# A change to a kernel

A Trainium2 kernel in raw Bass. Each change is traced through the code before it is run; then its result is given, and at the end why.

## The inputs

From the reference program:

~~~python
D_MODEL = 1024
BATCH = 1
SEQ = 512
DEPTH = 1
D_MIX = D_MODEL
RET_HEADS = 4
RET_WIDTH = D_MIX // 2
RET_HEAD_DIM = RET_WIDTH // RET_HEADS
RET_CHUNK = 128
ROPE_BASE = 10000.0
SGU_GROUPS = 4
SGU_WIDTH = D_MIX - RET_WIDTH
SGU_GROUP_DIM = SGU_WIDTH // SGU_GROUPS
SGU_CHUNK = 128
IN_COLS = 4 * RET_WIDTH + 2 * SGU_WIDTH
N_EXPERT_GROUPS = 4
EXPERTS_PER_GROUP = 8
TOP_K = 2
EXPERT_FF = D_MODEL // 4
ROUTER_BIAS_SCALE = 0.01
EPS = 1e-6
kernel_name = 'hybrid_retention_sgu_hmoe_block'
_drawn_inputs = setup_inputs
def setup_inputs(seed: int = 0) -> dict:
    key = jax.random.key(seed)
    ks = jax.random.split(key, 17)
    G, E, F = N_EXPERT_GROUPS, EXPERTS_PER_GROUP, EXPERT_FF
    nrm = jax.random.normal
    return {
        'x': nrm(ks[0], (BATCH, SEQ, D_MODEL), jnp.float32),
        'positions': jnp.broadcast_to(jnp.arange(SEQ, dtype=jnp.int32), (BATCH, SEQ)),
        'norm_mix_gain': 1.0 + 0.02 * nrm(ks[1], (DEPTH, D_MODEL), jnp.float32),
        'w_in': nrm(ks[2], (DEPTH, D_MODEL, IN_COLS), jnp.float32) * D_MODEL ** -0.5,
        'ret_gn_gain': 1.0 + 0.02 * nrm(ks[3], (DEPTH, RET_WIDTH), jnp.float32),
        'sgu_norm_gain': 1.0 + 0.02 * nrm(ks[4], (DEPTH, SGU_WIDTH), jnp.float32),
        'sgu_w': nrm(ks[5], (DEPTH, SGU_GROUPS, SGU_CHUNK, SGU_CHUNK), jnp.float32) * SGU_CHUNK ** -0.5,
        'sgu_b': 1.0 + 0.1 * nrm(ks[6], (DEPTH, SGU_GROUPS, SGU_CHUNK), jnp.float32),
        'w_out': nrm(ks[7], (DEPTH, D_MIX, D_MODEL), jnp.float32) * D_MIX ** -0.5,
        'norm_ffn_gain': 1.0 + 0.02 * nrm(ks[8], (DEPTH, D_MODEL), jnp.float32),
        'w_router_group': nrm(ks[9], (DEPTH, D_MODEL, G), jnp.float32) * D_MODEL ** -0.5,
        'b_router_group': ROUTER_BIAS_SCALE * nrm(ks[10], (DEPTH, G), jnp.float32),
        'w_router_expert': nrm(ks[11], (DEPTH, G, D_MODEL, E), jnp.float32) * D_MODEL ** -0.5,
        'b_router_expert': ROUTER_BIAS_SCALE * nrm(ks[12], (DEPTH, G, E), jnp.float32),
        'w_expert_gate_up': nrm(ks[13], (DEPTH, G, E, D_MODEL, F), jnp.float32) * D_MODEL ** -0.5,
        'w_expert_up': nrm(ks[14], (DEPTH, G, E, D_MODEL, F), jnp.float32) * D_MODEL ** -0.5,
        'w_expert_down': nrm(ks[15], (DEPTH, G, E, F, D_MODEL), jnp.float32) * F ** -0.5,
        'final_norm_gain': 1.0 + 0.02 * nrm(ks[16], (D_MODEL,), jnp.float32),
    }
def setup_inputs(seed=0):
    import zlib
    import numpy as np
    out = dict(_drawn_inputs(seed))
    spreads = {}
    factors = {'ret_gn_gain': 8.933,
     'sgu_norm_gain': 11.403,
     'b_router_group': 11.735,
     'b_router_expert': 18.801,
     'final_norm_gain': 8.176,
     'norm_ffn_gain': 2.748}
    for name, (base, spread) in spreads.items():
        noise = np.random.default_rng([zlib.crc32(name.encode()), seed]).standard_normal(out[name].shape)
        drawn = base * np.exp(spread * noise) if base else spread * noise
        out[name] = __import__('jax').numpy.asarray(drawn.astype(out[name].dtype))
    for name, factor in factors.items():
        out[name] = (out[name] * factor).astype(out[name].dtype)
    return out
~~~

## The kernel

This version passes the check below. Parts that the changes do not touch are left out, as marked.

~~~python
from contextlib import ExitStack
import numpy as np
import concourse.bass as bass
from concourse import mybir
P = 128
F32 = mybir.dt.float32
F32R = mybir.dt.float32r
F16 = mybir.dt.float16
I32 = mybir.dt.int32
U32 = mybir.dt.uint32
ALU = mybir.AluOpType
ACT = mybir.ActivationFunctionType
AX = mybir.AxisListType.X
D = 1024
S = 512
NT = S // P
ND = D // P
H = 4
DH = 128
HALF = DH // 2
R = H * DH
NB_IN = 6
NB = NB_IN + 2
G = 4
EPG = 8
NE = G * EPG
FF = 256
NF = FF // P
TOPK = 2
WIN = 64
RANKS = S
# ... lines 32 to 37 stand in the diff
MAGIC = 1.5 * 2.0 ** 23
PI_BELOW = 3.1415925
TWO_PI = (6.28125, 4059 * 2.0 ** -21, 2 * np.pi - 6.28125 - 4059 * 2.0 ** -21)
RAW = 4
RING = 6
GP = RING // 2
NGROUP = NPAIR // GP
LAST = NPAIR - GP * (NGROUP - 1)
SMALL = 16 * 15
BLOCK_COL = [1, 0, 2, 5, 4, 3]
KB, QB, VB, VSB, UB, GB = range(6)
STEPS = [(b, k) for b in range(NB_IN) for k in range(ND)] + \
        [(NB_IN + c, k) for c in range(2) for k in (4, 5, 6, 7, 0, 1, 2, 3)]
NSTEP = len(STEPS)
# ... lines 52 to 59 stand in the diff
    c[:, C_ID:C_ID + P] = np.eye(P)
    c[:, C_CAUSAL:C_CAUSAL + P] = i[:, None] <= i[None, :]
    gamma = 1.0 - 2.0 ** (-5.0 - np.arange(H))
# ... lines 63 to 68 left out
    h = np.zeros((P, H_N), np.float16)
    h[:, H_BEFORE:H_BEFORE + P] = i[:, None] < i[None, :]
# ... lines 71 to 79 stand in the diff
        self.banks, self.full, self.read, self.order = banks, full, read, {}
    def add(self, item):
        self.order[item] = len(self.order)
# ... lines 83 to 90 left out
    def wait_free(self, eng, item):
        i, before = self.turn(item)
        if before:
            eng.wait_ge(self.read[i], before)
    def wait_full(self, eng, item):
        i, before = self.turn(item)
        eng.wait_ge(self.full[i], before + 1)
    def wait_read(self, eng, item):
        i, before = self.turn(item)
        eng.wait_ge(self.read[i], before + 1)
class Chain:
    def __init__(self, eng, sem):
        self.eng, self.sem, self.n = eng, sem, 0
    def __call__(self, ins):
        ins.then_inc(self.sem, 1)
        self.n += 1
    def settle(self):
        self.eng.wait_ge(self.sem, self.n)
# ... lines 109 to 113 left out
def build(nc, A, out):
    ctx = ExitStack()
    with ctx:
        at = {"next": 0}
        base = (nc.sbuf_base + 63) // 64 * 64
        def place(name, shape, dt, offset):
            return nc.alloc_sbuf_tensor_at("sb_" + name, list(shape), dt, offset=base + offset)
        def sb(name, shape, dt=F32):
            size = int(np.prod(shape[1:])) * (2 if dt == F16 else 4)
            t = place(name, shape, dt, at["next"])
            at["next"] += (size + 31) // 32 * 32
            return t
        def psum(name):
            return ctx.enter_context(nc.psum_tensor("ps_" + name, [P, 512], F32))
        def sem(name):
            return ctx.enter_context(nc.semaphore(name))
        KiB = 1024
        const = sb("const", [P, C_N])
        consth = sb("consth", [P, H_N], F16)
# ... lines 133 to 153 left out
        e2 = sb("e2", [P, NT])
        gden = sb("gden", [P, NT])
        eden = sb("eden", [P, NT])
        gates = sb("gates", [P, TOPK, NT])
# ... lines 158 to 166 left out
        gexp = sb("gexp", [P, NT, G])
        eid = sb("eid", [P, NT, TOPK])
        pairs = sb("pairs", [P, NT, TOPK, NE], F16)
        picked = sb("picked", [P, NT, NE], F16)
        spick = sb("spick", [P, NT, TOPK, NE])
# ... lines 172 to 187 stand in the diff
        wgu = [place(f"wgu{i}", [P, ND, 2, FF], F32, ring + slot_size * i) for i in range(RING)]
        wd = [place(f"wd{i}", [P, NF, D], F32, ring + slot_size * i + 16 * KiB) for i in range(RING)]
        rows = ring + slot_size
# ... lines 191 to 212 left out
        mT_lo = place("mT_lo", [P, ND, S], F32R, rows + 88 * KiB)
        trig = place("trig", [P, 2, NT, HALF], F32, rows + 104 * KiB)
        sg_row = place("sg_row", [P, R], F32, rows + 106 * KiB)
# ... lines 216 to 231 stand in the diff
        s_sgw = sem("sgu_w_loaded")
# ... lines 233 to 261 left out
        s_exp = sem("softmax_exponentials_made")
        s_pick = sem("pairs_picked")
        s_crowd = sem("crowding_known")
        s_hot = sem("place_one_hots_made")
# ... lines 266 to 272 stand in the diff
        s_auxr = [sem(f"aux_bank_read{i}") for i in range(2)]
# ... lines 274 to 277 left out
        s_gu = sem("gate_up_done")
        s_silu = sem("silu_made")
        s_act = sem("activation_made")
# ... lines 281 to 289 stand in the diff
        g_ids = sem("general_row_numbers_summed")
        g_rowof = sem("general_row_numbers_made")
        g_xs = sem("general_rows_gathered")
        g_tr = sem("general_halves_transposed")
# ... lines 294 to 296 left out
        g_act = sem("general_activation_made")
# ... lines 298 to 308 stand in the diff
        c_act = sem("scalar_own_results")
# ... lines 310 to 342 left out
        before = consth[:, H_BEFORE:H_BEFORE + P]
# ... lines 344 to 354 left out
        def at_least(eng, sem, i, mul, add):
            if isinstance(i, int):
                if mul * i + add > 0:
                    eng.wait_ge(sem, mul * i + add)
            else:
                eng.wait_ge(sem, i * mul + add)
# ... lines 361 to 365 left out
        def comes(r, q):
            return not isinstance(r, int) or GP * r + q < NPAIR
        def if_crowded(eng):
            eng.wait_ge(s_crowd, 1)
# ... lines 370 to 376 stand in the diff
                main.wait_full(eng, (STEPS[g][0], NT - 1))
            else:
                eng.wait_ge(s_step, g + 1 - g // ND)
        def tokens(t):
            return slice(t * P, (t + 1) * P)
# ... lines 382 to 384 left out
        def _(sp):
            for t in range(NT):
                sp.dma_start(x[:, t, :], A["x"][0, tokens(t), :]).then_inc(s_x[t], 16)
            def gate(slot, e, sem):
                sp.dma_start(wgu[slot][:, :, 0, :], one(w_gate, e)).then_inc(sem, 16)
            def up(slot, e, sem):
                sp.dma_start(wgu[slot][:, :, 1, :], one(w_up, e)).then_inc(sem, 16)
            def gate_up(slot, e, sem):
                gate(slot, e, sem)
                up(slot, e, sem)
            def down(slot, e, sem):
                sp.dma_start(wd[slot][:], one(w_down, e)).then_inc(sem, 16)
            for g, (b, k) in enumerate(STEPS):
                if g >= RAW:
                    sp.wait_ge(s_whi, g - RAW + 1)
                    sp.wait_ge(s_wlo, g - RAW + 1)
                if b < NB_IN:
                    src = A["w_in"][0, tokens(k), BLOCK_COL[b] * R:(BLOCK_COL[b] + 1) * R]
                else:
                    src = A["w_out"][0, tokens(k), (b - NB_IN) * R:(b - NB_IN + 1) * R]
                sp.dma_start(w_raw[:, g % RAW, :], src).then_inc(s_raw[g % RAW], 16)
# ... lines 406 to 408 left out
                if g == 57:
                    aux.wait_read(sp, ("mT", NT - 2, 0))
                    aux.wait_read(sp, ("mT", NT - 1, 0))
# ... lines 412 to 421 left out
            main.wait_full(sp, (NB - 1, NT - 1))
            gate_up(4, 4, s_wgu[2])
            for t in range(NT):
# ... lines 425 to 431 stand in the diff
                down(slot, slot, s_wd[slot // 2])
# ... lines 433 to 445 left out
            sp.wait_ge(s_down, NPAIR)
            with if_crowded(sp):
                gate_up(0, 0, g_w)
                down(0, 0, g_w)
                with sp.Fori(1, NE) as e:
# ... lines 451 to 462 stand in the diff
            sp.wait_ge(s_stored, 16 * NT)
        @block.scalar
        def _(act):
            small = [0]
            def load(dst, src, slow=False):
                act.dma_start(dst, src, allow_slow_non_contiguous=slow).then_inc(s_small, 16)
# ... lines 469 to 586 left out
            act.activation(gexp[:], gsub[:], ACT.Exp).then_inc(s_exp, 1)
            act.wait_ge(s_arg, 2)
            act.activation(e2[:], esub[:], ACT.Exp).then_inc(s_exp, 1)
# ... lines 590 to 616 stand in the diff
        @block.gpsimd
        def _(pool):
            own = Chain(pool, c_pool)
            pool.wait_ge(s_const, 16)
            pool.wait_ge(s_small, SMALL)
            for n in range(2 * NT):
# ... lines 623 to 627 left out
                pool.tensor_tensor(dst[:, t], rot[:, n % 2, 0], spread(const[:, decay:decay + H], DH),
                                   ALU.mult).then_inc(s_rot, 1)
            for t in range(NT):
                main.wait_read(pool, (VSB, t))
                pool.tensor_tensor(vsq[:, t], vsrow4[:, t], vsrow4[:, t], ALU.mult).then_inc(s_vsq, 1)
# ... lines 633 to 636 left out
            for n in range(NT):
                pool.wait_ge(s_on, n + 1)
# ... lines 639 to 686 stand in the diff
            def rstd(kind, t, sds):
                dve.wait_ge(s_sd, sds)
                return dve.reciprocal(stat[:, 3 * kind + 2, t], stat[:, 3 * kind + 1, t])
            def rstd_of(kind, t):
                return stat[:, 3 * kind + 2, t:t + 1]
            def w_low(g):
# ... lines 693 to 695 left out
                if b < NB_IN:
                    ins = dve.scalar_tensor_tensor(dst, raw, gmix[:, k:k + 1], high.bitcast(F32),
                                                   ALU.mult, ALU.subtract)
                else:
                    ins = dve.tensor_tensor(dst, raw, high.bitcast(F32), ALU.subtract)
                ins.then_inc(s_wlo, 1)
            made = [0]
            def transposed_low(name, hi, lo, t, half):
# ... lines 704 to 706 left out
                at = (slice(None), half_rows(half), tokens(t))
# ... lines 708 to 742 left out
            own.settle()
            dve.tensor_scalar(ang[:, 0], ang[:, 0], PI_BELOW, -PI_BELOW, ALU.min, ALU.max
# ... lines 745 to 750 stand in the diff
                if n >= 2:
                    dve.wait_ge(s_rot, n - 1)
                ps = main.bank((b, t))[:, :].rearrange("p (x c) -> p x c", c=HALF)
                row = main.bank((b, t))[:, :].rearrange("p (h two c) -> p h two c", two=2, c=HALF)
# ... lines 755 to 762 left out
            def mask(n):
                aux.wait_full(dve, ("scores", n))
                dve.tensor_tensor(scT[:, n % 2], heads(aux.bank(("scores", n))), along(causal, H),
                                  ALU.mult).then_inc(aux.done(("scores", n)), 1)
# ... lines 767 to 775 left out
            def variance(n):
# ... lines 777 to 780 left out
                for h in range(H):
                    ins = dve.bn_aggr(gnaggr[:, n, h, :], gnstat[:, n, h, :])
# ... lines 783 to 894 left out
            dve.tensor_tensor(picked[:], pairs[:, :, 0], pairs[:, :, 1], ALU.add
                              ).then_inc(s_pick, 1)
# ... lines 897 to 902 stand in the diff
            total = main.bank(ranks)[:, NT * NE:(NT + 1) * NE]
            own(dve.tensor_tensor(spick[:], pairs[:], rank.unsqueeze(2).broadcast_to([P, NT, TOPK, NE]),
# ... lines 905 to 908 left out
            def one_hots(width, src, sem):
                for t in range(NT):
                    for pick in range(TOPK):
                        ins = dve.tensor_scalar(onehot[:, pick, t, 0:width],
                                                consth[:, H_PLACE:H_PLACE + width],
                                                src[:, t, pick:pick + 1], None, ALU.is_equal)
                ins.then_inc(sem, 1)
            def hot(r, q):
                first = isinstance(r, int) and GP * r + q == 0
                at_least(dve, s_moved, r, GP, q)
                at_least(dve, s_ids, r, GP, q)
                src = place_of if first else place_on
                one_hots(P, src, s_hot)
# ... lines 922 to 948 stand in the diff
                                  spread(gffn_s[:, half_rows(half)], width), ALU.mult).then_inc(sem, 1)
# ... lines 950 to 958 left out
            def transposed_acts(r, q):
# ... lines 960 to 985 stand in the diff
                    dve.wait_ge(g_hot, n + 1)
# ... lines 987 to 994 stand in the diff
                    dve.wait_ge(g_silu, n + 1)
                    dve.tensor_tensor(acts[0:WIN, :], silu_g[0:WIN, :], gate_up_bank[0:WIN, FF:2 * FF],
                                      ALU.mult).then_inc(g_act, 1)
                    dve.wait_ge(g_at, n + 1)
# ... lines 999 to 1006 stand in the diff
                own.settle()
# ... lines 1008 to 1022 stand in the diff
                for i, chunk in enumerate(chunks):
                    ins = pe.transpose(aux.bank(item)[:, i * P:(i + 1) * P], chunk, ident)
                ins.then_inc(aux.filled(item), 1)
# ... lines 1026 to 1028 left out
            def head_products(item, left, right):
                for h in range(H):
                    ins = pe.matmul(aux.bank(item)[:, h * P:(h + 1) * P], left(h), right(h),
                                    start=True, stop=True)
                ins.then_inc(aux.filled(item), 1)
            def do(item):
# ... lines 1035 to 1045 left out
                elif name in ("kT", "qT"):
                    t, = at
                    src, b = (krow, 0) if name == "kT" else (qrow, 1)
# ... lines 1049 to 1105 left out
                elif name == "ranks":
# ... lines 1107 to 1114 left out
                    for c in range(NT):
                        ins = pe.matmul(main.bank(item)[:, NT * NE:(NT + 1) * NE], ones,
                                        picked[:, c, :], start=(c == 0), stop=(c == NT - 1))
                    ins.then_inc(main.filled(item), 1)
            def step(g):
# ... lines 1120 to 1123 left out
                for t in range(NT):
                    if g == NB_IN * ND or g == NB_IN * ND + 4:
                        aux.wait_read(pe, ("mT", t, int(g == NB_IN * ND)))
# ... lines 1127 to 1132 left out
                    ins = pe.matmul(dst, low[:, k, tokens(t)], w_hi[:, slot, :],
                                    start=False, stop=last)
                    if last:
                        ins.then_inc(main.filled((b, t)), 1)
                    elif t == NT - 1:
                        ins.then_inc(s_step, 1)
# ... lines 1139 to 1146 left out
                while todo and todo[0][0] == g:
                    do(todo.pop(0)[1])
# ... lines 1149 to 1172 stand in the diff
                    ins = pe.transpose(act_bank[:, j * P:(j + 1) * P], cols[:, j, :], ident)
                ins.then_inc(sem, 1)
            def down(slots):
                for c in range(2):
                    for f in range(NF):
                        for i, slot in enumerate(slots):
                            half = slice(i * WIN, (i + 1) * WIN)
                            ins = pe.matmul(down_bank[c][half, :], actT[:, f, half],
                                            wd[slot][:, f, c * R:(c + 1) * R],
                                            start=(f == 0), stop=(f == NF - 1))
# ... lines 1183 to 1230 stand in the diff
                        pe.wait_ge(g_act, n + 1)
# ... lines 1232 to 1239 stand in the diff
    nc = bacc.Bacc("TRN2", target_bir_lowering=False, num_devices=1)
    wide, half = constants()
    arrays = {"in_" + n: np.ascontiguousarray(inputs[n]) for n in INPUTS}
    arrays["in_constants"], arrays["in_constants_half"] = wide, half
    A = {n[3:]: nc.dram_tensor(n, a.shape, mybir.dt.from_np(a.dtype), kind="ExternalInput").ap()
# ... lines 1245 to 1249 left out
~~~

## The check

Each version is built for the chip and then run in the instruction-level simulator with its race detector on. The run must end, and the outputs must be finite and agree with the reference within bounds. A version can fail by a data race, a semaphore race, a deadlock, NaN or inf, wrong values, a read of memory that it has not written, or a refusal by the build. The simulator fills memory that was never written with NaN and refuses most reads of bytes that still belong to an earlier tile.

## Change 1, to the kernel above

~~~diff
--- before.py
+++ after.py
@@ -32,6 +32,8 @@
 NWIN = RANKS // WIN
 UNUSED = 2048
 NPAIR = NE // 2
+GATE_STEP = 2.0 ** 11
+SUMS = 2 * NT
 EPS = 1e-6
 ROPE_BASE = 10000.0
 NEG = -3.0e38
@@ -52,8 +54,8 @@
 C_ID, C_CAUSAL = 0, 128
 C_QD, C_KD, C_CD, C_FREQ, C_I32, C_EPS = 256, 260, 264, 268, 332, 364
 C_N = 368
-H_BEFORE, H_ONES, H_PLACE, H_BASE, H_ROW = 0, 128, 256, 384, 416
-H_N = H_ROW + TOPK * NT * 2
+H_BEFORE, H_ONES, H_PLACE, H_BASE, H_TOKEN, H_NUMBER = 0, 128, 256, 384, 416, 420
+H_N = H_NUMBER + S
 def constants():
     c = np.zeros((P, C_N), np.float32)
     i = np.arange(P, dtype=np.float64)
@@ -71,9 +73,8 @@
     h[:, H_ONES:H_ONES + P] = 1.0
     h[:, H_PLACE:H_PLACE + P] = np.arange(P) % WIN + RANKS * (np.arange(P) // WIN)
     h[:, H_BASE:H_BASE + NE] = np.arange(NE) * (RANKS // P)
-    row = h[:, H_ROW:].reshape(P, TOPK, NT, 2)
-    row[...] = (i[:, None] + P * np.arange(NT) - UNUSED)[:, None, :, None]
-    row[:, 1, :, 1] += S
+    h[:, H_TOKEN:H_TOKEN + NT] = i[:, None] + P * np.arange(NT) - UNUSED
+    h[:, H_NUMBER:H_NUMBER + S] = np.arange(S)
     return c, h
 class Banks:
     def __init__(self, banks, full, read):
@@ -172,16 +173,27 @@
         place_of = sb("place_of", [P, NT, TOPK])
         place_on = sb("place_on", [P, NT, TOPK])
         onehot = sb("onehot", [P, TOPK, NT, P], F16)
-        row_of = sb("row_of", [P, GP, 2], I32)
+        values = sb("values", [P, TOPK, NT, 4], F16)
+        rest = sb("rest", [P, TOPK, NT])
+        scaled = sb("scaled", [P, 2, TOPK, NT])
+        row_of = sb("row_of", [P, GP, 1], I32)
+        summed = sb("summed", [P, GP, 4])
+        token_of = sb("token_of", [P, GP])
+        gate_rest = sb("gate_rest", [P, GP])
+        gate_of = sb("gate_of", [P, GP])
+        used = sb("used", [P, NT, TOPK])
+        spread_to = place("spread_to", [P, S], F32R, at["next"])
+        at["next"] += 2 * KiB
         x = sb("x", [P, NT, D])
         arena = at["next"]
         w_raw = place("w_raw", [P, RAW, R], F32, arena)
         w_hi = place("w_hi", [P, RAW, R], F32R, arena + 8 * KiB)
         w_lo = place("w_lo", [P, RAW, R], F32R, arena + 16 * KiB)
-        xs = place("xs", [P, D], F32, arena)
+        xs = [place(f"xs{i}", [P, D], F32, arena + at_kib * KiB) for i, at_kib in enumerate((0, 20, 16))]
         hx = place("hx", [P, NT, D], F32, arena + 4 * KiB)
         xsT = place("xsT", [P, ND, P], F32, arena + 4 * KiB)
-        ysb = place("ysb", [P, D], F32, arena + 8 * KiB)
+        y_hi = place("y_hi", [P, D], F32R, arena + 8 * KiB)
+        y_lo = place("y_lo", [P, D], F32R, arena + 12 * KiB)
         at["next"] = arena + 24 * KiB
         ring = at["next"]
         slot_size = 24 * KiB
@@ -216,16 +228,14 @@
         gn_row = place("gn_row", [P, R], F32, rows + 108 * KiB)
         wT = place("wT", [P, G, P], F32, rows + 110 * KiB)
         kvt = place("kvt", [P, H, DH], F32, rows + 112 * KiB)
-        gy = place("gy", [P, NT, TOPK, D], F32, ring)
-        outrow = place("outrow", [P, NT, D], F32, ring + 32 * KiB)
-        junk2 = place("junk2", [P, D], F32, ring + 48 * KiB)
+        outrow = place("outrow", [P, NT, D], F32, ring)
+        junk2 = place("junk2", [P, D], F32, ring + 16 * KiB)
         at["next"] = ring + RING * slot_size
         assert base + at["next"] <= nc.sbuf_usable_end, (base + at["next"], nc.sbuf_usable_end)
         orow_flat = orow[:].rearrange("p t h d -> p t (h d)")
         vsrow4 = vsrow[:].rearrange("p t (g c) -> p t g c", g=G)
         bk = [psum(f"bank{i}") for i in range(8)]
         hx_rows = nc.dram_tensor("hx_rows", [S, D], F32).ap()
-        y_rows = nc.dram_tensor("y_rows", [TOPK * S, D], F32).ap()
         s_x = [sem(f"x_loaded{t}") for t in range(NT)]
         s_const = sem("constants_loaded")
         s_small = sem("small_inputs_loaded")
@@ -266,7 +276,7 @@
         s_moved = sem("places_moved_on")
         s_ids = sem("row_numbers_summed")
         s_rowof = sem("row_numbers_made")
-        s_xs = sem("window_rows_gathered")
+        s_xs = [sem(f"window_rows_gathered{q}") for q in range(GP)]
         s_tr = sem("window_halves_transposed")
         s_xsT = sem("window_halves_ready")
         s_auxf = [sem(f"aux_bank_full{i}") for i in range(2)]
@@ -281,9 +291,14 @@
         s_at = sem("activation_transposed")
         s_actT = sem("transposed_activation_ready")
         s_down = sem("down_done")
-        s_yl = sem("expert_rows_left_half_made")
-        s_yr = sem("expert_rows_right_half_made")
-        s_yout = sem("expert_rows_stored")
+        s_summed = sem("place_values_read")
+        s_gpart = sem("place_gate_rests_made")
+        s_slotv = sem("place_gates_made")
+        s_yhi = sem("gated_high_made")
+        s_ylo = sem("gated_low_made")
+        s_spread = sem("spreading_one_hots_made")
+        s_sum = sem("token_sums_done")
+        s_added = sem("token_sums_added")
         g_w = sem("general_weights_loaded")
         g_hot = sem("general_one_hots_made")
         g_moved = sem("general_places_moved_on")
@@ -298,11 +313,15 @@
         g_at = sem("general_activation_transposed")
         g_actT = sem("general_transposed_activation_ready")
         g_down = sem("general_down_done")
-        g_yl = sem("general_rows_left_half_made")
-        g_yr = sem("general_rows_right_half_made")
-        g_yout = sem("general_rows_stored")
-        s_gy = [sem(f"pair_rows_loaded{i}") for i in range(NT)]
-        s_x2 = sem("experts_added")
+        g_summed = sem("general_place_values_read")
+        g_gpart = sem("general_place_gate_rests_made")
+        g_slotv = sem("general_place_gates_made")
+        g_yhi = sem("general_gated_high_made")
+        g_ylo = sem("general_gated_low_made")
+        g_spread = sem("general_spreading_one_hots_made")
+        g_sum = sem("general_token_sums_done")
+        g_added = sem("general_token_sums_added")
+        g_prep = sem("general_preparation_steps")
         s_out = sem("rows_finished")
         s_turn = sem("indirect_queue_turn")
         s_stored = sem("output_stored")
@@ -370,7 +389,9 @@
             return eng.If(eng.value_load(crowded[0:1, 0:1], min_val=0, max_val=1) >= 1)
         gate_up_bank, act_bank = bk[0], bk[1]
         down_bank = [bk[2], bk[3]]
-        ids_bank = bk[4]
+        ids_bank = bk[1]
+        NUMBERS = NF * P
+        sum_bank = [bk[4], bk[5]]
         half_bank = [bk[6], bk[7]]
         def wait_step(eng, g):
             if g % ND == ND - 1:
@@ -425,7 +446,7 @@
                 sp.wait_ge(s_hx, t + 1)
                 sp.dma_start(hx_rows[tokens(t), :], hx[:, t, :]).then_inc(s_hxout, 16)
             down(4, 4, s_wd[2])
-            sp.wait_ge(s_xs, 16)
+            sp.wait_ge(s_xs[0], 16)
             main.wait_full(sp, ("logits",))
             for slot in (3, 5):
                 gate_up(slot, slot, s_wgu[slot // 2])
@@ -451,12 +472,6 @@
                     sp.wait_ge(g_down, e * NWIN)
                     gate_up(0, e, g_w)
                     down(0, e, g_w)
-            sp.wait_ge(s_yout, 16 * NPAIR)
-            with if_crowded(sp):
-                sp.wait_ge(g_yout, 16 * NE * NWIN)
-            for t in range(NT):
-                sp.dma_start(gy[:, t], y_rows[:, :].rearrange("(k t p) d -> t p k d", k=TOPK, p=P)[t]
-                             ).then_inc(s_gy[t], 16)
             for t in range(NT):
                 sp.wait_ge(s_out, t + 1)
                 sp.dma_start(out[0, tokens(t), :], outrow[:, t, :]).then_inc(s_stored, 16)
@@ -590,27 +605,29 @@
             def silu(r, q):
                 at_least(act, s_gu, r, GP, q + 1)
                 act.activation(silu_g[:], gate_up_bank[:, 0:FF], ACT.Silu).then_inc(s_silu, 1)
-            def y_left(r, q):
+            def gated_high(r, q):
                 at_least(act, s_down, r, GP, q + 1)
-                at_least(act, s_yout, r, 16 * GP, 16 * q)
-                act.activation(ysb[:, 0:R], down_bank[0][:, :], ACT.Copy).then_inc(s_yl, 1)
+                for c in range(2):
+                    act.activation(y_hi[:, c * R:(c + 1) * R], down_bank[c][:, :], ACT.Copy,
+                                   scale=gate_of[:, q % GP:q % GP + 1]).then_inc(s_yhi, 1)
             def group(r, pairs):
                 for q in range(pairs):
                     silu(r, q)
-                    y_left(r, q)
+                    at_least(act, s_slotv, r, GP, q + 1)
+                    gated_high(r, q)
             group_loop(act, group)
             with if_crowded(act):
-                act.wait_ge(s_yout, 16 * NPAIR)
                 with act.Fori(0, NE * NWIN) as n:
                     act.wait_ge(g_gu, n + 1)
                     act.activation(silu_g[0:WIN, :], gate_up_bank[0:WIN, 0:FF], ACT.Silu
                                    ).then_inc(g_silu, 1)
                     act.wait_ge(g_down, n + 1)
-                    act.activation(ysb[0:WIN, 0:R], down_bank[0][0:WIN, :], ACT.Copy
-                                   ).then_inc(g_yl, 1)
-                    act.wait_ge(g_yout, n * 16 + 16)
-            for t in range(NT):
-                act.wait_ge(s_x2, t + 1)
+                    for c in range(2):
+                        act.activation(y_hi[0:WIN, c * R:(c + 1) * R], down_bank[c][0:WIN, :], ACT.Copy,
+                                       scale=gate_of[0:WIN, 0:1]).then_inc(g_yhi, 1)
+                act.wait_ge(g_added, 2 * NT * NE * NWIN)
+            for t in range(NT):
+                act.wait_ge(s_added, 2 * NT * (NPAIR - 1) + 2 * (t + 1))
                 sum_squares(t, 2, junk2[:])
                 act.wait_ge(s_ss, NT + t + 1)
                 deviation(2, slice(t, t + 1), stat[:, 6, t:t + 1], eps)
@@ -639,48 +656,36 @@
                 pool.tensor_tensor(orow_flat[:, n, :], orow_flat[:, n, :], gn_row[:], ALU.mult
                                    ).then_inc(s_og, 1)
             main.wait_full(pool, (NB - 1, NT - 1))
-            own(pool.memset(xs[:], 0.0))
+            own(pool.memset(xs[0][:], 0.0))
+            own(pool.memset(xs[1][:], 0.0))
             def gather(dst, rows, sem):
                 pool.indirect_dma_start(
                     out=dst, out_offset=None, in_=hx_rows[:, :],
                     in_offset=bass.IndirectOffsetOnAxis(ap=rows, axis=0),
                     bounds_check=S - 1, oob_is_err=False).then_inc(sem, 16)
-            def scatter(src, rows, sem):
-                pool.indirect_dma_start(
-                    out=y_rows[:, :], out_offset=bass.IndirectOffsetOnAxis(ap=rows, axis=0),
-                    in_=src, in_offset=None,
-                    bounds_check=TOPK * S - 1, oob_is_err=False).then_inc(sem, 16)
             def gather_pair(r, q):
                 at_least(pool, s_rowof, r, GP, q + 1)
-                at_least(pool, s_tr, r, 2 * GP, 2 * q)
+                at_least(pool, s_tr, r, 2 * GP, 2 * (q - GP + 1))
                 pool.sem_inc(s_turn, 1)
-                gather(xs[:], row_of[:, q % GP, 0:1], s_xs)
-            def scatter_pair(r, q):
-                at_least(pool, s_yl, r, GP, q + 1)
-                at_least(pool, s_yr, r, GP, q + 1)
-                pool.sem_inc(s_turn, 1)
-                scatter(ysb[:], row_of[:, q % GP, 1:2], s_yout)
+                gather(xs[q % GP][:], row_of[:, q % GP, :], s_xs[q % GP])
             pool.wait_ge(s_hxout, 16 * NT)
             own.settle()
             gather_pair(0, 0)
             gather_pair(0, 1)
+            own(pool.memset(xs[2][:], 0.0))
+            own.settle()
             def group(r, pairs):
                 for q in range(pairs):
                     if comes(r, q + 2):
                         gather_pair(r, q + 2)
-                    scatter_pair(r, q)
             group_loop(pool, group)
             with if_crowded(pool):
-                pool.wait_ge(s_yout, 16 * NPAIR)
+                pool.wait_ge(s_added, 2 * NT * NPAIR)
                 with pool.Fori(0, NE * NWIN) as n:
                     pool.wait_ge(g_rowof, n + 1)
                     pool.sem_inc(s_turn, 1)
-                    gather(xs[0:WIN, :], row_of[0:WIN, 0, 0:1], g_xs)
-                    pool.wait_ge(g_yl, n + 1)
-                    pool.wait_ge(g_yr, n + 1)
-                    pool.sem_inc(s_turn, 1)
-                    scatter(ysb[0:WIN, :], row_of[0:WIN, 0, 1:2], g_yout)
-                    pool.wait_ge(g_yout, n * 16 + 16)
+                    gather(xs[0][0:WIN, :], row_of[0:WIN, 0, :], g_xs)
+                pool.wait_ge(g_xs, 16 * NE * NWIN)
         @block.vector
         def _(dve):
             own = Chain(dve, c_dve)
@@ -745,6 +750,8 @@
                               ).then_inc(s_ang, 1)
             dve.tensor_tensor(wrt[:], wrt[:], spread(gffn[:], NE + G), ALU.mult).then_inc(s_wrt, 1)
             own(dve.memset(logit[:, :, NE + G:], NEG))
+            for pick in range(TOPK):
+                own(dve.tensor_copy(values[:, pick, :, 0], consth[:, H_TOKEN:H_TOKEN + NT]))
             def rotate(b, t):
                 n = NT * b + t
                 main.wait_full(dve, (b, t))
@@ -897,6 +904,27 @@
             dve.tensor_tensor(gsub[:], glog[:, :, 0:G], spread(gtop[:, :, 0], G), ALU.subtract
                               ).then_inc(s_arg, 1)
             dve.tensor_tensor(esub[:], etop[:, :, 1], etop[:, :, 0], ALU.subtract).then_inc(s_arg, 1)
+            dve.wait_ge(s_exp, 2)
+            own(dve.tensor_reduce(gden[:], gexp[:], AX, ALU.add))
+            own(dve.tensor_scalar(eden[:], e2[:], 1.0, None, ALU.add))
+            own.settle()
+            own(dve.tensor_tensor(eden[:], eden[:], gden[:], ALU.mult))
+            own.settle()
+            own(dve.reciprocal(gates[:, 0, :], eden[:]))
+            own.settle()
+            own(dve.tensor_tensor(gates[:, 1, :], gates[:, 0, :], e2[:], ALU.mult))
+            own.settle()
+            own(dve.tensor_copy(values[:, :, :, 1], gates[:]))
+            own.settle()
+            own(dve.tensor_tensor(rest[:], gates[:], values[:, :, :, 1], ALU.subtract))
+            own.settle()
+            own(dve.tensor_scalar(scaled[:, 0], rest[:], GATE_STEP, None, ALU.mult))
+            own.settle()
+            own(dve.tensor_copy(values[:, :, :, 2], scaled[:, 0]))
+            own.settle()
+            own(dve.tensor_tensor(scaled[:, 1], scaled[:, 0], values[:, :, :, 2], ALU.subtract))
+            own.settle()
+            own(dve.tensor_scalar(values[:, :, :, 3], scaled[:, 1], GATE_STEP, None, ALU.mult))
             ranks = ("ranks",)
             main.wait_full(dve, ranks)
             rank = main.bank(ranks)[:, 0:NT * NE].rearrange("p (t e) -> p t e", t=NT)
@@ -922,27 +950,34 @@
                 at_least(dve, s_hot, r, GP, q + 1)
                 dve.tensor_scalar(place_on[:], src[:], -2.0 * RANKS, None, ALU.add
                                   ).then_inc(s_moved, 1)
-            def row_numbers(r, q):
+            def numbers(i, wait, width, row, read, part, gate):
+                got = ids_bank[0:width, NUMBERS:NUMBERS + 4]
+                dve.tensor_scalar(row_of[0:width, i, :], got[:, 0:1], float(UNUSED), None, ALU.add
+                                  ).then_inc(row, 1)
+                dve.tensor_copy(summed[0:width, i, :], got).then_inc(read, 1)
+                wait(read)
+                dve.tensor_scalar(token_of[0:width, i:i + 1], summed[0:width, i, 0:1], float(UNUSED),
+                                  None, ALU.add)
+                dve.scalar_tensor_tensor(gate_rest[0:width, i:i + 1], summed[0:width, i, 3:4],
+                                         1 / GATE_STEP, summed[0:width, i, 2:3], ALU.mult, ALU.add
+                                         ).then_inc(part, 1)
+                wait(part)
+                dve.scalar_tensor_tensor(gate_of[0:width, i:i + 1], gate_rest[0:width, i:i + 1],
+                                         1 / GATE_STEP, summed[0:width, i, 1:2], ALU.mult, ALU.add
+                                         ).then_inc(gate, 1)
+            def pair_numbers(r, q):
                 at_least(dve, s_ids, r, GP, q + 1)
-                at_least(dve, s_yout, r, 16 * GP, 16 * (q - GP + 1))
-                dve.tensor_scalar(row_of[:, q % GP, :], ids_bank[:, 0:2], float(UNUSED), None, ALU.add
-                                  ).then_inc(s_rowof, 1)
+                at_least(dve, s_ylo, r, 2 * GP, 2 * (q - GP + 1))
+                numbers(q % GP, lambda sem: at_least(dve, sem, r, GP, q + 1), P,
+                        s_rowof, s_summed, s_gpart, s_slotv)
             hot(0, 0)
-            row_numbers(0, 0)
+            pair_numbers(0, 0)
             hot(0, 1)
-            row_numbers(0, 1)
+            pair_numbers(0, 1)
+            hot(0, 2)
             own(dve.tensor_reduce(most[:], total, AX, ALU.max))
             own.settle()
             dve.tensor_scalar(crowded[:], most[:], float(WIN), None, ALU.is_gt).then_inc(s_crowd, 1)
-            dve.wait_ge(s_exp, 2)
-            own(dve.tensor_reduce(gden[:], gexp[:], AX, ALU.add))
-            own(dve.tensor_scalar(eden[:], e2[:], 1.0, None, ALU.add))
-            own.settle()
-            own(dve.tensor_tensor(eden[:], eden[:], gden[:], ALU.mult))
-            own.settle()
-            own(dve.reciprocal(gates[:, 0, :], eden[:]))
-            own.settle()
-            own(dve.tensor_tensor(gates[:, 1, :], gates[:, 0, :], e2[:], ALU.mult))
             def gained(half, width, sem):
                 ps = half_bank[half][:, 0:4 * P].rearrange("p (k w) -> p k w", k=4)[:, :, 0:width]
                 dve.tensor_tensor(xsT[:, half_rows(half), 0:width], ps,
@@ -960,26 +995,56 @@
                 at_least(dve, s_at, r, GP, q + 1)
                 dve.tensor_copy(actT[:], act_bank[:, 0:NF * P].rearrange("p (j w) -> p j w", j=NF)
                                 ).then_inc(s_actT, 1)
-            def y_right(r, q):
-                at_least(dve, s_down, r, GP, q + 1)
-                at_least(dve, s_yout, r, 16 * GP, 16 * q)
-                dve.tensor_copy(ysb[:, R:D], down_bank[1][:, :]).then_inc(s_yr, 1)
+            def spreading(i, width, sem):
+                dve.tensor_scalar(spread_to[0:width, :], consth[0:width, H_NUMBER:H_NUMBER + S],
+                                  token_of[0:width, i:i + 1], None, ALU.is_equal).then_inc(sem, 1)
+            def gated_low(c, i, width, sem):
+                half = slice(c * R, (c + 1) * R)
+                dve.scalar_tensor_tensor(y_lo[0:width, half], down_bank[c][0:width, :],
+                                         gate_of[0:width, i:i + 1], y_hi[0:width, half].bitcast(F32),
+                                         ALU.mult, ALU.subtract).then_inc(sem, 1)
+            def gate_pair(r, q):
+                at_least(dve, s_sum, r, SUMS * GP, SUMS * q)
+                spreading(q % GP, P, s_spread)
+                for c in range(2):
+                    at_least(dve, s_yhi, r, 2 * GP, 2 * q + c + 1)
+                    gated_low(c, q % GP, P, s_ylo)
+            def add(i, sem):
+                t, c = divmod(i, 2)
+                to = x[:, t, c * R:(c + 1) * R]
+                dve.tensor_tensor(to, sum_bank[i % 2][:, :], to, ALU.add).then_inc(sem, 1)
+            def add_pair(r, q):
+                for i in range(SUMS):
+                    at_least(dve, s_sum, r, SUMS * GP, SUMS * q + i + 1)
+                    add(i, s_added)
             def group(r, pairs):
                 for q in range(pairs):
                     if comes(r, q + 2):
-                        hot(r, q + 2)
+                        pair_numbers(r, q + 2)
+                    if not isinstance(r, int) or r + q:
+                        add_pair(r, q - 1)
                     multiply(r, q)
-                    if comes(r, q + 2):
-                        row_numbers(r, q + 2)
                     transposed_acts(r, q)
                     if comes(r, q + 1):
                         gained_pair(r, q + 1)
-                    y_right(r, q)
+                    if comes(r, q + 3):
+                        hot(r, q + 3)
+                    gate_pair(r, q)
             gained_pair(0, 0)
             group_loop(dve, group)
+            add_pair(NGROUP - 1, LAST - 1)
             with if_crowded(dve):
-                dve.wait_ge(s_yout, 16 * NPAIR)
-                dve.tensor_copy(place_on[:], place_of[:]).then_inc(g_moved, 1)
+                prep = Chain(dve, g_prep)
+                dve.wait_ge(s_added, SUMS * NPAIR)
+                prep(dve.scalar_tensor_tensor(used[:], eid[:], -float(RANKS), place_of[:],
+                                              ALU.mult, ALU.add))
+                prep.settle()
+                prep(dve.tensor_scalar(used[:], used[:], float(WIN), None, ALU.is_ge))
+                prep(dve.tensor_scalar(place_on[:], place_of[:], 1.0, None, ALU.add))
+                prep.settle()
+                prep(dve.tensor_tensor(place_on[:], place_on[:], used[:], ALU.mult))
+                prep.settle()
+                dve.tensor_scalar(place_on[:], place_on[:], -1.0, None, ALU.add).then_inc(g_moved, 1)
                 with dve.Fori(0, NE * NWIN) as n:
                     dve.wait_ge(g_moved, n + 1)
                     one_hots(WIN, place_on, g_hot)
@@ -987,8 +1052,9 @@
                     dve.tensor_scalar(place_on[:], place_on[:], -float(WIN), None, ALU.add
                                       ).then_inc(g_moved, 1)
                     dve.wait_ge(g_ids, n + 1)
-                    dve.tensor_scalar(row_of[0:WIN, 0, :], ids_bank[0:WIN, 0:2], float(UNUSED), None,
-                                      ALU.add).then_inc(g_rowof, 1)
+                    numbers(0, lambda sem: dve.wait_ge(sem, n + 1), WIN, g_rowof, g_summed, g_gpart,
+                            g_slotv)
+                    spreading(0, WIN, g_spread)
                     for half in range(2):
                         dve.wait_ge(g_tr, n * 2 + (half + 1))
                         gained(half, WIN, g_xsT)
@@ -999,8 +1065,12 @@
                     dve.tensor_copy(actT[:], act_bank[:, 0:NF * P].rearrange("p (j w) -> p j w", j=NF)
                                     ).then_inc(g_actT, 1)
                     dve.wait_ge(g_down, n + 1)
-                    dve.tensor_copy(ysb[0:WIN, R:D], down_bank[1][0:WIN, :]).then_inc(g_yr, 1)
-                    dve.wait_ge(g_yout, n * 16 + 16)
+                    for c in range(2):
+                        dve.wait_ge(g_yhi, n * 2 + (c + 1))
+                        gated_low(c, 0, WIN, g_ylo)
+                    for i in range(SUMS):
+                        dve.wait_ge(g_sum, n * SUMS + (i + 1))
+                        add(i, g_added)
             dve.wait_ge(s_gain, 16)
             def finish(t):
                 own(rstd(2, slice(t, t + 1), 2 + NT + t))
@@ -1008,15 +1078,7 @@
                 dve.scalar_tensor_tensor(outrow[:, t, :], x[:, t, :], rstd_of(2, t), gain_row[:],
                                          ALU.mult, ALU.mult).then_inc(s_out, 1)
             for t in range(NT):
-                dve.wait_ge(s_gy[t], 16)
-                own(dve.scalar_tensor_tensor(x[:, t, :], gy[:, t, 0, :], gates[:, 0, t:t + 1],
-                                             x[:, t, :], ALU.mult, ALU.add))
-                own.settle()
-                dve.scalar_tensor_tensor(x[:, t, :], gy[:, t, 1, :], gates[:, 1, t:t + 1], x[:, t, :],
-                                         ALU.mult, ALU.add).then_inc(s_x2, 1)
-                if t:
-                    finish(t - 1)
-            finish(NT - 1)
+                finish(t)
         @block.tensor
         def _(pe):
             def transposes(item, chunks, last=None):
@@ -1149,24 +1211,33 @@
             def row_sums(width, sem):
                 for pick in range(TOPK):
                     for t in range(NT):
-                        c = H_ROW + 2 * (NT * pick + t)
-                        ins = pe.matmul(ids_bank[0:width, 0:2], onehot[:, pick, t, 0:width],
-                                        consth[:, c:c + 2], start=(pick + t == 0),
+                        ins = pe.matmul(ids_bank[0:width, NUMBERS:NUMBERS + 4],
+                                        onehot[:, pick, t, 0:width], values[:, pick, t, :],
+                                        start=(pick + t == 0),
                                         stop=(pick == TOPK - 1 and t == NT - 1))
                 ins.then_inc(sem, 1)
-            def window_halves(sem):
+            def window_halves(xs, sem):
                 for half in range(2):
                     for i, cols in enumerate(every_kth(xs, half)):
                         ins = pe.transpose(half_bank[half][:, i * P:(i + 1) * P], cols, ident)
                     ins.then_inc(sem, 1)
-            def gate_up(slots):
+            def gate_up(slots, between=lambda k: None):
                 for k in range(ND):
                     for i, slot in enumerate(slots):
                         half = slice(i * WIN, (i + 1) * WIN)
                         ins = pe.matmul(gate_up_bank[half, :], xsT[:, k, half],
                                         wgu[slot][:, k].rearrange("p w f -> p (w f)"),
                                         start=(k == 0), stop=(k == ND - 1))
+                    if k < ND - 1:
+                        between(k)
                 return ins
+            def token_sums(i, width, sem):
+                t, c = divmod(i, 2)
+                for y in (y_hi, y_lo):
+                    ins = pe.matmul(sum_bank[i % 2][:, :], spread_to[0:width, tokens(t)],
+                                    y[0:width, c * R:(c + 1) * R], start=(y is y_hi),
+                                    stop=(y is y_lo))
+                ins.then_inc(sem, 1)
             def transposed_acts(sem):
                 cols = acts[:].rearrange("p (q j) -> p j q", j=NF)
                 for j in range(NF):
@@ -1183,48 +1254,57 @@
                 return ins
             def pair_rows(r, q):
                 at_least(pe, s_hot, r, GP, q + 1)
-                at_least(pe, s_rowof, r, GP, q)
+                at_least(pe, s_summed, r, GP, q)
                 row_sums(P, s_ids)
+            def pair_sum(r, q, i):
+                at_least(pe, s_spread, r, GP, q + 1)
+                at_least(pe, s_ylo, r, 2 * GP, 2 * q + 2)
+                at_least(pe, s_added, r, SUMS * GP, SUMS * q + i - 1)
+                token_sums(i, P, s_sum)
             def pair_halves(r, q):
-                at_least(pe, s_xs, r, 16 * GP, 16 * (q + 1))
+                at_least(pe, s_xs[q % GP], r, 16, 16 * (q // GP + 1))
                 at_least(pe, s_xsT, r, 2 * GP, 2 * q)
-                window_halves(s_tr)
+                window_halves(xs[q % GP], s_tr)
             def pair_gate_up(r, q):
                 at_least(pe, s_xsT, r, 2 * GP, 2 * q + 2)
                 at_least(pe, s_act, r, GP, q)
                 at_least(pe, s_wgu[q % GP], r, 64, 64 * (q // GP + 1))
-                gate_up((2 * q % RING, 2 * q % RING + 1)).then_inc(s_gu, 1)
+                def between(k):
+                    if k >= 3 and (not isinstance(r, int) or r + q):
+                        for i in (2 * (k - 3), 2 * (k - 3) + 1):
+                            pair_sum(r, q - 1, i)
+                gate_up((2 * q % RING, 2 * q % RING + 1), between).then_inc(s_gu, 1)
             def pair_down(r, q):
                 at_least(pe, s_act, r, GP, q + 1)
                 transposed_acts(s_at)
                 at_least(pe, s_wd[q % GP], r, 32, 32 * (q // GP + 1))
                 at_least(pe, s_actT, r, GP, q + 1)
-                at_least(pe, s_yl, r, GP, q)
-                at_least(pe, s_yr, r, GP, q)
+                at_least(pe, s_ylo, r, 2 * GP, 2 * q)
                 down((2 * q % RING, 2 * q % RING + 1)).then_inc(s_down, 1)
             def group(r, pairs):
                 for q in range(pairs):
+                    if comes(r, q + 2):
+                        pair_rows(r, q + 2)
                     pair_gate_up(r, q)
                     if comes(r, q + 1):
                         pair_halves(r, q + 1)
-                    if comes(r, q + 2):
-                        pair_rows(r, q + 2)
                     pair_down(r, q)
             pair_rows(0, 0)
             pair_rows(0, 1)
             pair_halves(0, 0)
             pe.wait_ge(s_crowd, 1)
             group_loop(pe, group)
+            for i in range(SUMS):
+                pair_sum(NGROUP - 1, LAST - 1, i)
             with if_crowded(pe):
-                pe.wait_ge(s_yl, NPAIR)
-                pe.wait_ge(s_yr, NPAIR)
+                pe.wait_ge(s_added, SUMS * NPAIR)
                 with pe.Fori(0, NE) as e:
                     with pe.Fori(0, NWIN) as w:
                         n = e * NWIN + w
                         pe.wait_ge(g_hot, n + 1)
                         row_sums(WIN, g_ids)
                         pe.wait_ge(g_xs, n * 16 + 16)
-                        window_halves(g_tr)
+                        window_halves(xs[0], g_tr)
                         pe.wait_ge(g_xsT, n * 2 + 2)
                         pe.wait_ge(g_w, e * 48 + 48)
                         gate_up((0,)).then_inc(g_gu, 1)
@@ -1232,8 +1312,13 @@
                         transposed_acts(g_at)
                         pe.wait_ge(g_actT, n + 1)
                         down((0,)).then_inc(g_down, 1)
-                        pe.wait_ge(g_yl, n + 1)
-                        pe.wait_ge(g_yr, n + 1)
+                        pe.wait_ge(g_spread, n + 1)
+                        pe.wait_ge(g_ylo, n * 2 + 2)
+                        for i in range(SUMS):
+                            if i >= 2:
+                                pe.wait_ge(g_added, n * SUMS + (i - 1))
+                            token_sums(i, WIN, g_sum)
+                        pe.wait_ge(g_added, n * SUMS + SUMS)
 def kernel(**inputs):
     from concourse import bacc
     from concourse.bass_utils import run_bass_kernel_spmd
~~~

### Trace

1. The diff, in order.
 - Constants: `GATE_STEP`, `SUMS = 8`; `consth` grows from 432 to 932 columns (`H_TOKEN`, `H_NUMBER`).
 - Allocation: `values`, `rest`, `scaled`, `summed`, `token_of`, `gate_rest`, `gate_of`, `used`, `spread_to` are new. `xs` becomes three buffers at arena +0, +20 and +16 KiB. `y_hi`/`y_lo` sit at +8/+12 KiB, `outrow` and `junk2` move to ring +0/+16 KiB, and `gy` and `y_rows` go.
 - Semaphores: three `s_xs`, a new family for sums and gates, the `y` stores removed.
 - Banks: `ids_bank = bk[1]` columns 256..259, sums in `bk[4]`, `bk[5]`.
 - ACT: gated high part. Pool: no scatter, gathers in rotation. DVE: gates earlier, place values, low part, adds into `x`. PE: row sums of four columns, sums between gate/up steps.

2. Group count: NPAIR = 16, GP = 3, NGROUP = 5, LAST = 16 - 12 = 4. The last group has pairs 12..15, and pair 15 uses slot 15 % 3 = 0. The indexing `q % GP` and `q // GP` handles q = 3: `s_xs[0]` must reach 16·4 + 16·2 = 96, the sixth gather on it (pairs 0,3,6,9,12,15). The counts agree.

3. Does the arena overlap? `hx` covers +4..20 KiB, so `xs[0]` (0..4) and `xs[1]` (20..24) are outside it, while `xs[2]` (16..20) lies on `hx[:, 3]`. The first two memsets follow `main.wait_full(pool, (NB - 1, NT - 1))`, after the last read of `w_lo`. The memset of `xs[2]` follows `s_hxout >= 64` and, through `gather_pair(0, 1)`, `s_rowof >= 2`. That lies behind the ranks, and so behind the logits. `own.settle()` follows it before any gather there.

4. Are stale rows harmful? Unused places have a token sum of 0, so `row_of` is 2048 and the gather skips them. `xs` then holds zeros or old finite rows; the gate is 0 and token 2048 matches no number 0..511. The row contributes finite zero.

5. `values`: column 0 is token - 2048, from -2048 to -1537, exact in fp16. Columns 1..3 split the gate with steps of 2^11, each dependent line separated by `own.settle()`. Column 3 has no settle right after it, but PE waits for `s_hot`, raised by a later DVE instruction; the same queue is FIFO per the Trainium skill's TensorE page. Each place has one (token, pick), so the eight-matmul sum returns the parts. The gates now need `s_exp >= 2` earlier. Both `s_arg` increments precede that wait, so no cycle appears.

6. `numbers`: `summed` is read after `wait(read)`, `gate_rest` after `wait(part)`. `token_of` has no increment of its own, but precedes the `part` instruction, whose completion is awaited before `spreading`. Slot reuse for q waits for `s_ylo >= 2(q-2)`, both halves of pair q-3. ACT's read of `gate_of` and the gather's read of `row_of` came before those.

7. Does `bk[1]` collide, since number sums and act transposes share it? For middle q, PE runs rows(q+2), gate/up(q), halves(q+1), down(q). Before rows(q+2), down(q-1) waited for `s_actT`, so DVE's copy of the transposes is done. DVE reads numbers(q+2) before `multiply(q)`, which raises `s_act`; PE's next transposes wait for that. `start` clears bits of the whole bank, as the Trainium skill's PSUM page states, but neither group is open across the other. At startup `s_summed` orders rows 0, 1 and 2. Main bank rotation is left out; the printed order of accesses shows no conflict.

8. Do PE and DVE lock? Group q: PE rows(q+2) needs `s_hot >= q+3`, made by hot(q+2) at the end of DVE's group q-1 (hot 0..2 before the loop). DVE numbers(q+2) needs those sums. PE then enters gate/up and at k = 3..6 issues sums 0..7 of pair q-1, needing `s_spread >= q` and `s_ylo >= 2q`, both from gate_pair(q-1). DVE runs add_pair(q-1) next, before waiting on pair q's activation. Sum i waits for `s_added >= 8(q-1)+i-1`: i = 0 needs add 6 of the earlier pair, i = 1 add 7, i = 2 add 0 of this pair. Those are exactly the readers of its bank. Everything advances. For q = 0 the guard skips sums; after the loop pair 15's sums and adds are issued on both sides.

9. Reuse of `y_hi`: ACT writes for q after `s_down >= q+1`; sums of q-1 stand before down(q) in PE order. `y_lo` and `spread_to`: DVE waits for `s_sum >= 8q`. `down_bank`: PE waits for `s_ylo >= 2q`. DVE reads bank c only after `s_yhi >= 2q+c+1`, so ACT is done with that bank by then.

10. Adds into `x`: the same half-tile is rewritten one pair later. That add waits for a sum whose PE wait covered the earlier add, so the same-engine read-after-write has a semaphore. ACT's final squares wait for 8·15 + 2(t+1), exactly tile t's two halves. `finish` comes after `s_sd`.

11. `outrow` lies on `wgu[0]` and `junk2` on `wd[0]`, both last read by pair 15. The final adds follow its sums, which follow its down product; both are free.

12. Gather order: gather q+2 waits for `s_tr >= 2q`, so its `xs` slot (pair q-1) has been transposed, and only one gather is in flight per semaphore.

13. General branch: `used` keeps ranks of 64 or more, others become -1 and only decrease, so no token is added twice. DVE's `g_xsT` increments follow `gate_of`, so ACT through `g_gu` sees it. PE ends each trip with `g_added >= 8n+8`. The drawn router makes an expert above 64 of 512·2/32 = 32 expected rows unlikely.

14. Operands: F32R matmul operands are written as F32R; two-tensor DVE operations take one PSUM tensor; the gate scale is a `[P, 1]` fp32 pointer, which ACTIVATE allows. Space grows by about 3.4 KiB: 1000 bytes in `consth`, 2048 in `spread_to`, the rest small. Much of the fixed allocation is left out, so the total cannot be formed.

15. No failure was reached. The riskiest new access is the shared `bk[1]`; it closes with `at_least(pe, s_summed, r, GP, q)` and the `s_act`/`s_actT` waits. The remaining doubt is the unseen space total and bank rotation. The forecast is a pass.

Verdict before the run: it passes the check (chance of passing: 80 in 100).

### Result

The version passed the check.

## Why change 1 passed

A near version failed with a semaphore race:

~~~text
SemaphoreRace: SP (I-371) waits for semaphore $146 window_rows_gathered >= 16, which can be met by Pool (I-1159) (incremented it to 16) and also by Pool (I-1164) (incremented it to 32): on hardware the wait may pass after either.
~~~

From that version to this one:

~~~diff
--- before.py
+++ after.py
@@ -277,5 +277,5 @@
         s_ids = sem("row_numbers_summed")
         s_rowof = sem("row_numbers_made")
-        s_xs = sem("window_rows_gathered")
+        s_xs = [sem(f"window_rows_gathered{q}") for q in range(GP)]
         s_tr = sem("window_halves_transposed")
         s_xsT = sem("window_halves_ready")
@@ -447,5 +447,5 @@
                 sp.dma_start(hx_rows[tokens(t), :], hx[:, t, :]).then_inc(s_hxout, 16)
             down(4, 4, s_wd[2])
-            sp.wait_ge(s_xs, 16)
+            sp.wait_ge(s_xs[0], 16)
             main.wait_full(sp, ("logits",))
             for slot in (3, 5):
@@ -668,5 +668,5 @@
                 at_least(pool, s_tr, r, 2 * GP, 2 * (q - GP + 1))
                 pool.sem_inc(s_turn, 1)
-                gather(xs[q % GP][:], row_of[:, q % GP, :], s_xs)
+                gather(xs[q % GP][:], row_of[:, q % GP, :], s_xs[q % GP])
             pool.wait_ge(s_hxout, 16 * NT)
             own.settle()
@@ -1263,5 +1263,5 @@
                 token_sums(i, P, s_sum)
             def pair_halves(r, q):
-                at_least(pe, s_xs, r, 16 * GP, 16 * (q + 1))
+                at_least(pe, s_xs[q % GP], r, 16, 16 * (q // GP + 1))
                 at_least(pe, s_xsT, r, 2 * GP, 2 * q)
                 window_halves(xs[q % GP], s_tr)
~~~

The change lets gathers overlap. `gather_pair` now waits for `2 * (q - GP + 1)` on `s_tr`, which is -4 for pair 0, -2 for pair 1 and 0 for pair 2, so none of the first three itself waits on `s_tr`. The kernel before the change asked for `2 * q`: pair 1's gather needed both halves of pair 0 transposed, and that followed PE's wait for gather 0.

With one `s_xs`, `sp.wait_ge(s_xs, 16)` could then be met by increments of either gather, and the message says so: Pool I-1159 brings it to 16, I-1164 to 32. Likely these are gathers 0 and 1. The Trainium skill's DMA page gives the reason: engines finish independently, so 16 can be a mixture of two DMAs.

The passing lines are `gather(xs[q % GP][:], row_of[:, q % GP, :], s_xs[q % GP])`, `sp.wait_ge(s_xs[0], 16)` and the `pair_halves` wait of `16 * (q // GP + 1)`. The next gather on `s_xs[0]` is pair 3's, which waits for `s_tr` at 2. PE issued those transposes after seeing `s_xs[0]` at 16, so gather 0 is complete before gather 3 starts, and SP's wait has one meaning.

On a chip. No chip run of this version is shown, and a pass in the simulator leaves that open.

The trace in hindsight. The forecast was right. Step 12 decided it: `s_tr >= 2q` before gather q+2 leaves only one gather in flight per semaphore, and step 2's count of 96 for pair 15 recounts correctly. SP's wait on `s_xs[0]` was not traced by name, but step 12's fact covers it.

Step 11 says of `wgu[0]` and `wd[0]` "both last read by pair 15". That is true only when the crowded branch is skipped; there `gate_up((0,))` and `down((0,))` read slot 0 again, before the final rows.

The pass settles the open space total and the bank rotation as far as the check reaches. Steps 3, 7 and 14 leaned on left-out lines. Step 13 holds the branch unlikely; whether it was executed is not shown.

To carry over. When a buffer is multiplied so that several DMAs can be in flight, check every wait on their completion semaphore, including waits on other engines, and confirm that a DMA on that semaphore which a wait does not count starts only after that wait, or after the full count it waits for was observed.
